# A change to a kernel

A Trainium2 kernel in Tile. Each change is traced through the code before it is run; then its result is given, and at the end why.

## The inputs

From the reference program:

~~~python
D_MODEL = 2048
BATCH = 1
SEQ = 512
DEPTH = 1
CHUNK = 64
N_META = 16
PAD_LEAD = CHUNK - N_META
EPS = 1e-6
SSD_HEADS = 32
SSD_HEAD_DIM = 64
D_SSD = SSD_HEADS * SSD_HEAD_DIM
SSD_GROUPS = 8
SSD_HEADS_PER_GROUP = SSD_HEADS // SSD_GROUPS
D_STATE = 128
CONV_WIDTH = 4
D_CONV = D_SSD + 2 * SSD_GROUPS * D_STATE
ATT_Q_HEADS = 16
ATT_KV_HEADS = 4
ATT_REP = ATT_Q_HEADS // ATT_KV_HEADS
ATT_HEAD_DIM = 64
D_ATT = ATT_Q_HEADS * ATT_HEAD_DIM
D_KV = ATT_KV_HEADS * ATT_HEAD_DIM
WINDOW = 128
WINDOW_CHUNKS = WINDOW // CHUNK
BAND = (WINDOW_CHUNKS + 1) * CHUNK
ROPE_THETA = 10000.0
D_MIX = D_SSD + D_ATT
D_IN_PROJ = D_SSD + D_CONV + SSD_HEADS + D_ATT + 2 * D_KV + D_ATT
kernel_name = "hymba_ssd_swa_sink_streaming_layer"
_drawn_inputs = setup_inputs
def setup_inputs(seed: int = 0) -> dict:
    key = jax.random.key(seed)
    ks = jax.random.split(key, 14)
    f32 = jnp.float32
    x = jax.random.normal(ks[0], (BATCH, SEQ, D_MODEL), f32)
    meta_tokens = jax.random.normal(ks[1], (N_META, D_MODEL), f32)
    norm_pre_w = 1.0 + 0.01 * jax.random.normal(ks[2], (DEPTH, D_MODEL), f32)
    w_in = jax.random.normal(ks[3], (DEPTH, D_MODEL, D_IN_PROJ), f32) * D_MODEL ** -0.5
    conv_w = jax.random.normal(ks[4], (DEPTH, CONV_WIDTH, D_CONV), f32) * CONV_WIDTH ** -0.5
    conv_b = 0.02 * jax.random.normal(ks[5], (DEPTH, D_CONV), f32)
    dt0 = jnp.exp(jax.random.uniform(ks[6], (DEPTH, SSD_HEADS), f32,
                                     minval=math.log(1e-3), maxval=math.log(1e-1)))
    dt_bias = dt0 + jnp.log(-jnp.expm1(-dt0))
    a_log = jnp.log(jax.random.uniform(ks[7], (DEPTH, SSD_HEADS), f32, minval=1.0, maxval=16.0))
    d_skip = 1.0 + 0.01 * jax.random.normal(ks[8], (DEPTH, SSD_HEADS), f32)
    ssd_norm_w = 1.0 + 0.01 * jax.random.normal(ks[9], (DEPTH, D_SSD), f32)
    attn_sinks = 0.5 * jax.random.normal(ks[10], (DEPTH, ATT_Q_HEADS), f32)
    w_out = jax.random.normal(ks[11], (DEPTH, D_MIX, D_MODEL), f32) * D_MIX ** -0.5
    norm_post_w = 1.0 + 0.01 * jax.random.normal(ks[12], (DEPTH, D_MODEL), f32)
    return {"x": x, "meta_tokens": meta_tokens, "norm_pre_w": norm_pre_w, "w_in": w_in,
            "conv_w": conv_w, "conv_b": conv_b, "dt_bias": dt_bias, "a_log": a_log,
            "d_skip": d_skip, "ssd_norm_w": ssd_norm_w, "attn_sinks": attn_sinks,
            "w_out": w_out, "norm_post_w": norm_post_w}
def setup_inputs(seed=0):
    import zlib
    import numpy as np
    out = dict(_drawn_inputs(seed))
    spreads = {}
    factors = {'norm_pre_w': 5.152,
     'd_skip': 64.0,
     'ssd_norm_w': 63.424,
     'attn_sinks': 8.0,
     'norm_post_w': 46.9,
     'conv_b': 8.0}
    for name, (base, spread) in spreads.items():
        noise = np.random.default_rng([zlib.crc32(name.encode()), seed]).standard_normal(out[name].shape)
        drawn = base * np.exp(spread * noise) if base else spread * noise
        out[name] = __import__('jax').numpy.asarray(drawn.astype(out[name].dtype))
    for name, factor in factors.items():
        out[name] = (out[name] * factor).astype(out[name].dtype)
    return out
~~~

## The kernel

This version passes the check below.

~~~python
from contextlib import ExitStack
import concourse.bass as bass
import concourse.tile as tile
from concourse import mybir
from concourse._compat import with_exitstack
F32 = mybir.dt.float32
F32R = mybir.dt.float32r
AF = mybir.ActivationFunctionType
ALU = mybir.AluOpType
AX = mybir.AxisListType
PSUM = bass.MemoryType.PSUM
DRAM = bass.MemoryType.DRAM
P = 128
D = 2048
NM = 16
S = 512
T = NM + S
NKT = D // P
NT = S // P
HB = NM + 256
NH = 32
EPS = 1e-6
N_TILES = 68
NKO = 24
NST = 2
KH = NKO // 2
X_ROW = 576
C_ID, C_UC, C_MID, C_MSK, C_UM = 0, 128, 256, 384, 512
C_COS, C_SIN = 528, 528 + T
C_TOT = 528 + 2 * T
P_CW, P_CB, P_NW, P_DS, P_SK, P_DTB, P_AL = 0, 128, 160, 176, 192, 200, 232
P_TOT = 264
PM_X, PM_W, PM_TOT = 128, 384, 640
GROUP = [[("x", 0), ("z", 0), ("x", 1), ("z", 1)]] * 7 + [[("x", 0), ("x", 1), ("z", 0), ("z", 1)]]
@with_exitstack
def hybrid_layer(ctx, tc, x, pre, npre, w_in, w_dt, par, w_out, npost, cst, out):
    nc = tc.nc
    def sb(name, bufs=1, **kw):
        return tc.tile_pool(name=name, bufs=bufs, **kw)
    cpool = ctx.enter_context(sb("consts"))
    wpool = ctx.enter_context(sb("weights"))
    mapool = ctx.enter_context(sb("mix_att"))
    pj = ctx.enter_context(tc.tile_pool(name="pj", bufs=4, space=PSUM))
    wk = ctx.enter_context(tc.tile_pool(name="wk", bufs=4, space=PSUM))
    dpool = ctx.enter_context(tc.tile_pool(name="dram", bufs=1, space=DRAM))
    gap = ctx.enter_context(sb("gap", side="right"))
    gap.tile([P, 72], F32, name="gap")
    xpool = tc.alloc_tile_pool(name="xT", bufs=1)
    vpool = tc.alloc_tile_pool(name="conv", bufs=1)
    def bank(pool, name):
        return pool.tile([P, 512], F32, tag="b", name=name)
    ident = cpool.tile([P, P], F32, name="ident")
    nc.sync.dma_start(ident, cst[:, C_ID:C_ID + P])
    kc = cpool.tile([P, C_COS - C_UC], F32, name="kc")
    pr = cpool.tile([P, P_TOT], F32, name="pr")
    cw = pr[:, P_CW:P_CW + P].rearrange("p (a b) -> p a b", b=4)
    cb = cpool.tile([P, 32], F32, name="cb")
    hw = cpool.tile([P, 16], F32, name="hw")
    epsc = cpool.tile([P, 1], F32, name="epsc")
    nc.vector.memset(epsc, EPS)
    clock = [0.0]
    tasks = []
    def wake():
        while True:
            due = [t for t in tasks if t[0] <= clock[0]]
            if not due:
                return
            t = min(due, key=lambda v: v[0])
            tasks.remove(t)
            step(t[1])
    def step(gen):
        try:
            d = next(gen)
            tasks.append((clock[0] + d, gen))
        except StopIteration:
            pass
    def spawn(gen, delay=0.0):
        tasks.append((clock[0] + delay, gen))
    def tick(us):
        clock[0] += us
        wake()
    def pe(us):
        clock[0] += us
    NCI = 2 * N_TILES
    NCH = NCI + 7 * KH
    wsum = dpool.tile([4, 2, KH // 2, P, 1024], F32, name="wsum")
    def w_block(rows, cols):
        return w_out[2 * cols:2 * cols + 2, rows * KH // 2:(rows + 1) * KH // 2]
    W_SRC = [w_block(0, 0), wsum[1], w_block(1, 0), wsum[0], wsum[2], w_block(1, 1), wsum[3]]
    staged, ready = {}, {}
    pools = {}
    nload, nsplit = [0], [0]
    def load(upto):
        while nload[0] < min(upto, NCH):
            n = nload[0]
            if n % 4 > 1 and "o" in pools:
                st = pools["o"].tile([P, 1024], F32, tag="st", bufs=2, name=f"st{n}")
            else:
                st = wpool.tile([P, 1024], F32, tag="st", bufs=NST, name=f"st{n}")
            if n < NCI:
                src = w_in[n // 2, :, 1024 * (n % 2):1024 * (n % 2 + 1)]
            else:
                m = (n - NCI) % KH
                src = W_SRC[(n - NCI) // KH][m % 2, m // 2]
            nc.sync.dma_start(st, src)
            staged[n] = st
            nload[0] += 1
    def split_w(upto):
        while nsplit[0] < min(upto, NCH):
            n = nsplit[0]
            st = staged.pop(n)
            hi = wpool.tile([P, 1024], F32R, tag="hi", bufs=3, name=f"hi{n}")
            lo = wpool.tile([P, 1024], F32R, tag="lo", bufs=3, name=f"lo{n}")
            nc.scalar.copy(hi, st)
            nc.vector.tensor_tensor(lo, st, hi.bitcast(F32), ALU.subtract)
            ready[n] = (hi, lo)
            nsplit[0] += 1
    def use(n):
        split_w(n + (2 if n == NCI else 3))
        load(n + 3 + (4 if "o" in pools else NST))
        return ready.pop(n)
    wi = [0]
    xhg, xlg = [], []
    xpool.tile([P, 112], F32, name="xgap")
    for q in range(4):
        for xs_, nm in ((xhg, "xh"), (xlg, "xl")):
            xs_.append(xpool.tile([P, 4, X_ROW], F32R, name=f"{nm}{q}")[:, :, 0:T])
    xh = [xhg[k // 4][:, k % 4, :] for k in range(NKT)]
    xl = [xlg[k // 4][:, k % 4, :] for k in range(NKT)]
    def k_step(pieces, wh, wl, k):
        terms = ((wh, xh), (wh, xl), (wl, xh))
        if wi[0] == N_TILES and k == NKT - 1:
            terms = (terms[0], terms[2], terms[1])
        for j, (wt, xt) in enumerate(terms):
            for ps, a, b in pieces:
                nc.tensor.matmul(ps, wt, xt[k][:, a:b], start=(k == 0 and j == 0), stop=(k == NKT - 1 and j == 2))
    def banks(i, full):
        if full == "tail":
            return [(bank(pj, f"pa{i}")[:, 0:HB - 12], 12, HB), (bank(pj, f"pb{i}")[:, 0:T - HB], HB, T)]
        if full:
            return [(bank(pj, f"pa{i}")[:, 0:HB], 0, HB), (bank(pj, f"pb{i}")[:, 0:T - HB], HB, T)]
        return [(bank(pj, f"pa{i}"), NM, T)]
    def project(full):
        i = wi[0]
        wi[0] += 1
        pieces = banks(i, full)
        for h in range(2):
            hi, lo = use(2 * i + h)
            for kk in range(8):
                k_step(pieces, hi[:, kk * P:(kk + 1) * P], lo[:, kk * P:(kk + 1) * P], 8 * h + kk)
                tick(0.675 if full else 0.648)
        return pieces
    dtT = vpool.tile([P, T], F32, tag="xs", bufs=2, name="dtT")[0:NH, :]
    ones = cpool.tile([P, P], F32R, name="ones")
    nc.vector.memset(ones.bitcast(F32), 1.0)
    HALVES = (slice(0, 1024), slice(1024, D))
    with sb("pro", side="right") as pp:
        nwr = pp.tile([1, D], F32, name="nwr")
        nc.scalar.dma_start(nwr, npre.unsqueeze(0))
        pm = pp.tile([P, PM_TOT], F32, name="pm0")
        nc.sync.dma_start(pm, pre)
        nw = pp.tile([P, D], F32, name="nw")
        wd = pp.tile([P, NKT * NH], F32, name="wd")
        wdh = pp.tile([P, NKT, 2 * NH], F32R, name="wdh")
        ss = [pp.tile([P, 2], F32, name=f"ss{j}") for j in range(NT + 1)]
        nc.scalar.activation(ss[4][:, 0:1], epsc, AF.Sqrt)
        xts = {}
        for j in range(1, NT + 1):
            xts[j] = pp.tile([P, D], F32, name=f"x{j}")
            for cs in HALVES:
                nc.sync.dma_start(xts[j][:, cs], x[(j - 1) * P:j * P, cs])
            if j == 2:
                nc.sync.dma_start(wd, w_dt)
                load(NST)
        nc.sync.dma_start(pr, par)
        nc.sync.dma_start(kc, cst[:, C_UC:C_COS])
        def stats(j):
            junk = pp.tile([P, 1024], F32, tag="jk", bufs=1, name=f"jk{j}")
            for h, cs in enumerate(HALVES):
                nc.scalar.activation(junk, xts[j][:, cs], AF.Square, accum_out=ss[j][:, h:h + 1])
                if h == 0:
                    nc.scalar.activation(ss[j][:, 0:1], ss[j][:, 0:1], AF.Identity, bias=epsc, scale=1.0 / D)
            nc.scalar.activation(ss[j][:, 1:2], ss[j][:, 1:2], AF.Sqrt, bias=ss[j][:, 0:1], scale=1.0 / D)
        def norm(j, hs=(0, 1)):
            if 0 in hs:
                nc.vector.reciprocal(ss[j][:, 1:2], ss[j][:, 1:2])
            for cs in [HALVES[h] for h in hs]:
                xt = xts[j][:, cs]
                nc.vector.scalar_tensor_tensor(xt, xt, ss[j][:, 1:2], nw[:, cs], ALU.mult, ALU.mult)
        turned = {}
        def turn(j, qs, pool=wk):
            for q in qs:
                tp = turned[j, q] = bank(pool, f"xt{j}_{q}").rearrange("p (k t) -> p k t", t=P)
                for kk in range(4):
                    k = 4 * q + kk
                    nc.tensor.transpose(tp[:, kk, :], xts[j][:, k * P:(k + 1) * P], ident)
        def turn_meta():
            tp = bank(pj, "xt0")
            for b in range(2):
                nc.tensor.transpose(tp[:, b * P:(b + 1) * P], pm[:, PM_X + b * P:PM_X + (b + 1) * P], ident)
            tv = tp[:, 0:2 * P].rearrange("p (b t s) -> p b t s", b=2, s=8)
            for q in range(4):
                for b in range(2):
                    turned[0, q, b] = tv[:, b, :, 2 * q:2 * q + 2].rearrange("p t s -> p s t")
        def evac(j, qs, hi):
            c0, c1 = (NM + (j - 1) * P, NM + j * P) if j else (0, NM)
            for q in qs:
                parts = [(turned[j, q], slice(0, 4))] if j else [(turned[0, q, b], slice(b, 4, 2)) for b in range(2)]
                for tv, ks in parts:
                    dh = xhg[q][:, ks, c0:c1]
                    if hi:
                        (nc.scalar.copy if j else nc.vector.tensor_copy)(dh, tv)
                    else:
                        nc.vector.tensor_tensor(xlg[q][:, ks, c0:c1], tv, dh.bitcast(F32), ALU.subtract)
        def dt_half(half):
            a, b = ((0, HB), (HB, T))[half]
            pd = bank(pj, f"pdt{half}")[0:2 * NH, 0:b - a]
            steps = [(1, k) for k in range(12)] + [(0, k) for k in range(4)] + [(1, k) for k in range(12, 15)]
            steps += [(0, k) for k in range(4, 16)] + [(1, 15)]
            for n, (h, k) in enumerate(steps):
                if h:
                    nc.tensor.matmul(pd, wdh[:, k, :], xh[k][:, a:b], start=(n == 0), stop=(n == 31))
                else:
                    nc.tensor.matmul(pd[0:NH], wdh[:, k, 0:NH], xl[k][:, a:b], start=False, stop=False)
            return pd
        def dt_sum(half, pd):
            a, b = ((0, HB), (HB, T))[half]
            nc.scalar.copy(dtT[:, a:b], pd[NH:2 * NH])
            nc.vector.tensor_tensor(dtT[:, a:b], dtT[:, a:b], pd[0:NH], ALU.add)
        def k_half(half, ks):
            for k in ks:
                hi, lo = kt0[k // 8]
                kk = k % 8
                k_step(pieces0[half:half + 1], hi[:, kk * P:(kk + 1) * P], lo[:, kk * P:(kk + 1) * P], k)
        def warm(pool, n):
            wp = bank(pool, "warm")
            for _ in range(n):
                nc.tensor.matmul(wp[:, 0:P], ident, ident, start=True, stop=True)
        def high(n):
            hi = wpool.tile([P, 1024], F32R, tag="hi", bufs=3, name=f"hi{n}")
            nc.scalar.copy(hi, staged[n])
            return hi
        def low(n, hi):
            lo = wpool.tile([P, 1024], F32R, tag="lo", bufs=3, name=f"lo{n}")
            nc.vector.tensor_tensor(lo, staged.pop(n), hi.bitcast(F32), ALU.subtract)
            nsplit[0] = n + 1
            ready[n] = (hi, lo)
        def weights_row(c):
            wb = bank(wk, f"nw{c}")
            cs = slice(c * 512, (c + 1) * 512)
            nc.tensor.matmul(wb, ones[0:1, :].bitcast(F32), nwr[:, cs], start=True, stop=True)
            nc.vector.tensor_copy(nw[:, cs], wb)
        ET = mybir.EngineType
        with tc.manual_schedule(engines={ET.PE, ET.Activation, ET.DVE, ET.Pool}):
            weights_row(0)
            junk = pp.tile([P, 1024], F32, tag="jk", bufs=1, name="jk0")
            nc.scalar.activation(junk[:, 0:256], pm[:, PM_X:PM_X + 256], AF.Square, accum_out=ss[0][:, 0:1])
            weights_row(1)
            sp = bank(pj, "ms0")
            nc.tensor.matmul(sp[:, 0:1], pm[:, 0:P], ss[0][:, 0:1], start=True, stop=True)
            nc.scalar.activation(ss[0][:, 1:2], sp[:, 0:1], AF.Sqrt, bias=epsc, scale=1.0 / D)
            weights_row(2)
            nc.vector.reciprocal(ss[0][:, 1:2], ss[0][:, 1:2])
            x0 = pm[:, PM_X:PM_X + 256]
            nc.vector.scalar_tensor_tensor(x0, x0, ss[0][:, 1:2], pm[:, PM_W:PM_W + 256], ALU.mult, ALU.mult)
            stats(1)
            norm(1, (0,))
            weights_row(3)
            turn_meta()
            norm(1, (1,))
            evac(0, range(4), True)
            stats(2)
            turn(1, (0, 1))
            warm(pj, 2)
            turn(1, (2, 3))
            evac(1, range(4), True)
            wdv = wd.rearrange("p (k c) -> p k c", c=NH)
            nc.scalar.copy(wdh[:, :, 0:NH], wdv)
            norm(2)
            warm(pj, 6)
            turn(2, (0, 1, 2), pj)
            evac(0, range(4), False)
            evac(1, range(4), False)
            turn(2, (3,))
            evac(2, range(4), True)
            nc.vector.tensor_tensor(wdh[:, :, NH:2 * NH], wdv, wdh[:, :, 0:NH].bitcast(F32), ALU.subtract)
            warm(wk, 8)
            evac(2, range(4), False)
            h0 = high(0)
            low(0, h0)
            stats(3)
            norm(3)
            h1 = high(1)
            stats(4)
            low(1, h1)
            load(2 + NST)
            norm(4)
            pd0 = dt_half(0)
            pieces0 = banks(0, True)
            kt0 = [ready.pop(0), ready.pop(1)]
            k_half(0, range(6))
            turn(3, range(4))
            evac(3, range(4), True)
            k_half(0, range(6, 12))
            evac(3, range(4), False)
            turn(4, (0, 1))
            k_half(0, range(12, 16))
            turn(4, (2, 3))
            evac(4, range(4), True)
            evac(4, range(4), False)
            dt_sum(0, pd0)
            nc.vector.tensor_scalar(pr[:, P_CW:P_CW + P], pr[:, P_CW:P_CW + P], 0.5, None, ALU.mult)
            nc.vector.tensor_scalar(cb, pr[:, P_CB:P_CB + 32], 0.5, None, ALU.mult)
            nc.vector.tensor_scalar(hw, pr[:, P_NW:P_NW + 16], 0.5, None, ALU.mult)
            split_w(3)
            load(3 + NST)
            k_half(1, range(16))
            dt_sum(1, dt_half(1))
        wi[0] = 1
    NJ = NT + 1
    W5 = NJ * NH
    dt = cpool.tile([P, NJ, NH], F32, name="dt")
    dtm = cpool.tile([NM, NH], F32, name="dtm")
    acs = cpool.tile([P, NT * NH], F32, name="acs")
    dte = cpool.tile([P, NT, NH], F32, name="dte")
    cdec = cpool.tile([P, NT * NH], F32, name="cdec")
    scr = dpool.tile([2, NH, NT, P], F32, name="scr")
    mix = [None] * NKO
    ap = tc.alloc_tile_pool(name="att", bufs=1, side="right", reuse_waits="tile")
    rt = ap.tile([P, 2 * T], F32, name="rt")
    nc.sync.dma_start(rt, cst[:, C_COS:C_TOT])
    cos, sin = rt[:, 0:T], rt[:, T:2 * T]
    def steps():
        sp = ap
        tp = bank(wk, "dtp")
        for j in range(NT):
            nc.tensor.transpose(tp[:, j * NH:(j + 1) * NH], dtT[:, NM + j * P:NM + (j + 1) * P], ident[0:NH, 0:NH])
        nc.tensor.transpose(tp[0:NM, NT * NH:W5], dtT[:, 0:NM], ident[0:NH, 0:NH])
        pe(0.3)
        xr = sp.tile([P, NJ, NH], F32, name="xr")
        nc.vector.memset(xr, 0.0)
        bias = pr[:, P_DTB:P_DTB + NH]
        nc.vector.tensor_tensor(xr[:, 0:NT, :], tp[:, 0:NT * NH].rearrange("p (j h) -> p j h", h=NH),
                                bias.unsqueeze(1).to_broadcast([P, NT, NH]), ALU.add)
        nc.vector.tensor_tensor(xr[0:NM, NT, :], tp[0:NM, NT * NH:W5], bias[0:NM], ALU.add)
        u = sp.tile([P, NJ, NH], F32, name="u")
        w = sp.tile([P, NJ, NH], F32, tag="w", bufs=1, name="w")
        lw = sp.tile([P, NJ, NH], F32, name="lw")
        ea = sp.tile([P, NH], F32, name="ea")
        nc.vector.scalar_tensor_tensor(u, xr, -1.0, xr, ALU.mult, ALU.min)
        nc.scalar.activation(u, u, AF.Exp)
        nc.scalar.activation(ea, pr[:, P_AL:P_AL + NH], AF.Exp)
        nc.vector.tensor_scalar(w, u, 1.0, None, ALU.add)
        nc.scalar.activation(lw, w, AF.Ln)
        nc.vector.scalar_tensor_tensor(u, w, -1.0, u, ALU.add, ALU.subtract)
        nc.vector.reciprocal(w, w)
        nc.vector.tensor_tensor(u, u, w, ALU.mult)
        nc.vector.tensor_tensor(lw, lw, u, ALU.subtract)
        nc.vector.scalar_tensor_tensor(dt, xr, 0.0, lw, ALU.max, ALU.add)
        da = sp.tile([P, NJ, NH], F32, tag="w", bufs=1, name="da")
        nc.vector.scalar_tensor_tensor(da, dt, -1.0, ea.unsqueeze(1).to_broadcast([P, NJ, NH]), ALU.mult, ALU.mult)
        yield 14.0
        daf = da.rearrange("p j h -> p (j h)")
        cm = bank(wk, "cm")
        nc.tensor.matmul(cm[:, 0:P], kc[:, C_UC - P:C_UC - P + P], daf[:, 0:P], start=True, stop=True)
        nc.tensor.matmul(cm[:, P:2 * P], kc[:, C_MID - P:C_MID - P + P], daf[:, 0:P], start=True, stop=True)
        nc.tensor.matmul(cm[:, 2 * P:3 * P], ones.bitcast(F32), daf[:, 0:P], start=True, stop=True)
        nc.tensor.matmul(cm[0:NM, 3 * P:3 * P + NH], kc[0:NM, C_UM - P:C_UM - P + NM], daf[0:NM, P:W5], start=True, stop=True)
        pe(0.9)
        nc.vector.tensor_copy(acs, cm[:, 0:P])
        mid = sp.tile([P, P], F32, name="mid")
        nc.scalar.copy(mid, cm[:, P:2 * P])
        nc.scalar.activation(cdec, cm[:, 2 * P:3 * P], AF.Exp)
        en = sp.tile([P, P], F32, tag="en", bufs=1, name="en")
        nc.vector.tensor_tensor(en, cm[:, 2 * P:3 * P], mid, ALU.subtract)
        nc.vector.tensor_tensor(en, en, acs, ALU.subtract)
        nc.scalar.activation(dte.rearrange("p j h -> p (j h)"), en, AF.Exp)
        nc.scalar.activation(dtm, cm[0:NM, 3 * P:3 * P + NH], AF.Exp)
        nc.vector.tensor_tensor(dtm, dtm, dt[0:NM, NT, :], ALU.mult)
        ec = sp.tile([P, P], F32, tag="en", bufs=1, name="ec")
        nc.vector.tensor_tensor(ec, acs, mid, ALU.add)
        nc.scalar.activation(ec, ec, AF.Exp)
        yield 8.0
        tr = bank(wk, "tr")
        nc.tensor.transpose(tr[:, 0:P], acs, ident)
        nc.tensor.transpose(tr[:, P:2 * P], ec, ident)
        pe(0.25)
        rows = sp.tile([P, 2, P], F32, name="rows")
        nc.vector.tensor_copy(rows.rearrange("p a l -> p (a l)"), tr[:, 0:2 * P])
        yield 3.0
        for j in range(NT):
            nc.sync.dma_start(scr[:, :, j, :].rearrange("a h l -> h a l"), rows[j * NH:(j + 1) * NH])
    kh = ap.tile([P, 4, T], F32R, name="kh")
    kl = ap.tile([P, 4, T], F32R, name="kl")
    vt = ap.tile([P, NT, 256], F32, name="vt")
    vm = ap.tile([NM, 256], F32, name="vm")
    pbuf = ap.tile([P, 8, 256], F32, name="pbuf")
    pbv = pbuf.rearrange("p (j c) k -> p j c k", c=2)
    nc.vector.memset(pbv[:, 0, 0, 80:144], 0.0)
    nc.vector.memset(pbv[:, 1:4, 0, 192:256], 0.0)
    nc.vector.memset(pbv[:, 1:4, 1, 0:64], 0.0)
    def rope(pieces, dst, name):
        base = pieces[0][1]
        for ps, a, b in pieces:
            n = b - a
            sw = ap.tile([P, 512], F32, tag="sw", bufs=1, name=f"sw{name}{a}")
            for r0, r1 in ((0, 32), (32, 0), (64, 96), (96, 64)):
                nc.scalar.copy(sw[r0:r0 + 32, 0:n], ps[r1:r1 + 32, :])
            d = dst[:, a - base:b - base]
            nc.vector.tensor_tensor(d, ps, cos[:, a:b], ALU.mult)
            nc.vector.tensor_tensor(sw[:, 0:n], sw[:, 0:n], sin[:, a:b], ALU.mult)
            nc.vector.tensor_tensor(d, d, sw[:, 0:n], ALU.add)
    def keys(t, pieces):
        kr = ap.tile([P, T], F32, tag="kr", bufs=1, name=f"kr{t}")
        rope(pieces, kr, f"k{t}")
        for hh in range(2):
            src = kr[64 * hh:64 * hh + 64, :]
            g = 2 * t + hh
            own = kh[64 * hh:64 * hh + 64, g, :]
            for half in (hh, 1 - hh):
                rows = slice(64 * half, 64 * half + 64)
                nc.scalar.activation(kh[rows, g, :], src, AF.Copy, scale=0.125)
            for half in range(2):
                rows = slice(64 * half, 64 * half + 64)
                nc.vector.scalar_tensor_tensor(kl[rows, g, :], src, 0.125, own.bitcast(F32),
                                               ALU.mult, ALU.subtract)
    def values(t, pieces):
        vv = ap.tile([P, T], F32, tag="kr", bufs=1, name=f"vv{t}")
        for ps, a, b in pieces:
            nc.scalar.copy(vv[:, a:b], ps)
        yield 6.0
        tp = bank(wk, f"vtp{t}")
        for j in range(NT):
            nc.tensor.transpose(tp[:, j * P:(j + 1) * P], vv[:, NM + j * P:NM + (j + 1) * P], ident)
        tq = bank(wk, f"vtq{t}")
        nc.tensor.transpose(tq[0:NM, 0:P], vv[:, 0:NM], ident)
        pe(0.5)
        nc.vector.tensor_copy(vt[:, :, t * P:(t + 1) * P], tp.rearrange("p (j c) -> p j c", c=P))
        nc.vector.tensor_copy(vm[:, t * P:(t + 1) * P], tq[0:NM, 0:P])
    def weight_sums():
        w11, w12, w21, w22 = [w_block(r, c) for r in range(2) for c in range(2)]
        moves = [((0, w12, None), (2, w22, None)), ((0, w11, ALU.add), (2, w12, ALU.add)),
                 ((1, wsum[2], None),), ((1, w11, ALU.add),), ((3, wsum[1], None),), ((3, w21, ALU.add),)]
        for c in range(0, KH // 2, 2):
            for mv in moves:
                for d, src, op in mv:
                    for b in range(2):
                        kw = {} if op is None else {"accum_op": op}
                        nc.gpsimd.dma_start(wsum[d, b, c:c + 2], src[b, c:c + 2], max_dma_last_dim=4096, **kw)
                yield 14.0
    spawn(weight_sums(), 6.0)
    keys(0, pieces0)
    spawn(steps(), 3.0)
    keys(1, project(True))
    spawn(values(0, project(True)))
    wake()
    spawn(values(1, project(True)))
    wake()
    gates = {}
    def attend(hp, pieces):
        kv = hp // 2
        qr = ap.tile([P, S], F32, tag="qr", bufs=1, name=f"qr{hp}")
        rope(pieces, qr, f"q{hp}")
        qs = ap.tile([P, 8, 2, 64], F32R, tag="qs", bufs=1, name=f"qs{hp}")
        for hh in range(2):
            own = slice(64 * hh, 64 * hh + 64)
            oth = slice(64 - 64 * hh, 128 - 64 * hh)
            qv = qr[own, :].rearrange("p (c t) -> p c t", t=64)
            nc.scalar.copy(qs[own, :, hh, :], qv)
            nc.vector.tensor_tensor(qs[oth, :, hh, :], qv, qs[own, :, hh, :].bitcast(F32), ALU.subtract)
        yield 10.0
        sink = pr[:, P_SK + hp:P_SK + hp + 1]
        mx = ap.tile([P, 8], F32, tag="mx", bufs=2, name=f"mx{hp}")
        ng = ap.tile([P, 8], F32, tag="ng", bufs=2, name=f"ng{hp}")
        sm = ap.tile([P, 8], F32, tag="sm", bufs=2, name=f"sm{hp}")
        es = ap.tile([P, 8], F32, tag="es", bufs=2, name=f"es{hp}")
        def span(i):
            if i < 2:
                return 0, (80, 144)[i], 0
            o = 64 * (i % 2)
            return o, o + 192, NM + (i // 2 - 1) * P + o
        for j in range(NT):
            sv = bank(wk, f"sc{hp}_{j}").rearrange("p (c k) -> p c k", c=2)
            for c in range(2):
                o0, o1, t0 = span(2 * j + c)
                lq = qs[:, 2 * j + c].rearrange("p h t -> p (h t)")
                nc.tensor.matmul(sv[:, c, o0:o1], lq, kh[:, kv, t0:t0 + o1 - o0], start=True, stop=False)
                nc.tensor.matmul(sv[:, c, o0:o1], lq, kl[:, kv, t0:t0 + o1 - o0], start=False, stop=True)
            pe(0.43)
            for i in (2 * j, 2 * j + 1):
                o0, o1, _ = span(i)
                nc.vector.tensor_reduce(mx[:, i:i + 1], sv[:, i % 2, o0:o1], AX.X, ALU.max)
            nc.vector.tensor_scalar(ng[:, 2 * j:2 * j + 2], mx[:, 2 * j:2 * j + 2], sink, -1.0, ALU.max, ALU.mult)
            for i in (2 * j, 2 * j + 1):
                o0, o1, _ = span(i)
                nc.scalar.activation(pbuf[:, i, o0:o1], sv[:, i % 2, o0:o1], AF.Exp, bias=ng[:, i:i + 1],
                                     accum_out=sm[:, i:i + 1])
        nc.scalar.activation(es, ng, AF.Exp, bias=sink)
        nc.vector.tensor_tensor(sm, sm, es, ALU.add)
        nc.vector.reciprocal(sm, sm)
        for i in range(8):
            o0, o1, _ = span(i)
            nc.vector.tensor_scalar(pbuf[:, i, o0:o1], pbuf[:, i, o0:o1], sm[:, i:i + 1], None, ALU.mult)
        yield 9.0
        pts = []
        tm = bank(wk, f"ptm{hp}")
        for sl in range(2):
            nc.tensor.transpose(tm[0:NM, sl * P:(sl + 1) * P], pbuf[:, sl, 0:16], ident)
        pm = ap.tile([NM, 2, 2, 64], F32, tag="pm", bufs=1, name=f"pm{hp}")
        nc.vector.tensor_copy(pm.rearrange("p a b c -> p (a b c)"), tm[0:NM, 0:2 * P])
        for kt in range(NT):
            nsl = 4 if kt < NT - 1 else 2
            tp = bank(wk, f"ptp{hp}_{kt}")
            for sl in range(nsl):
                i = 2 * kt + sl
                src = pbuf[:, i, 16:144] if i < 2 else (pbuf[:, i, 128:256] if sl < 2 else pbuf[:, i, 0:128])
                nc.tensor.transpose(tp[:, sl * P:(sl + 1) * P], src, ident)
            pe(0.11 * nsl)
            pt = ap.tile([P, 4, 2, 64], F32, tag="pt", bufs=4, name=f"pt{hp}_{kt}")
            nc.scalar.copy(pt.rearrange("p a b c -> p (a b c)")[:, 0:nsl * P], tp[:, 0:nsl * P])
            pts.append(pt)
            if kt % 2:
                yield 1.5
        yield 2.0
        av = bank(wk, f"av{hp}")
        for j in range(NT):
            terms = []
            for h in range(2):
                cs = slice(kv * 64, kv * 64 + 64)
                prev = (vm[:, cs], pm[:, :, h, :]) if j == 0 else (vt[:, j - 1, cs], pts[j - 1][:, 2:4, h, :])
                terms.append((prev, (vt[:, j, cs], pts[j][:, 0:2, h, :])))
            for s_ in range(2):
                for h in range(2):
                    lt, rh = terms[h][s_]
                    nc.tensor.matmul(av[h * 64:h * 64 + 64, j * P:(j + 1) * P], lt, rh,
                                     start=(s_ == 0), stop=(s_ == 1))
        pe(2.2)
        while hp not in gates:
            yield 1.0
        if hp % 2 == 0:
            mix[hp // 2] = mapool.tile([P, 2, S], F32, tag="m", bufs=4, name=f"ma{hp}")
        m = mix[hp // 2][:, hp % 2]
        nc.vector.scalar_tensor_tensor(m, av, 0.5, gates[hp], ALU.mult, ALU.mult)
    for hp in range(8):
        spawn(attend(hp, project(False)))
        wake()
        gp = project(False)[0][0]
        gs = ap.tile([P, S], F32, tag="gs", bufs=2, name=f"gs{hp}")
        th = ap.tile([P, S], F32, tag="gt", bufs=1, name=f"gt{hp}")
        nc.scalar.activation(th, gp, AF.Tanh, scale=0.5)
        nc.vector.scalar_tensor_tensor(gs, th, 1.0, gp, ALU.add, ALU.mult)
        gates[hp] = gs
    ub = [vpool.tile([P, T + 3], F32, name=f"ub{i}") for i in range(2)]
    for t in ub:
        nc.vector.memset(t[:, 0:3], 0.0)
    nconv = [0]
    def conv(pieces, ct, tag, bufs, c0=0):
        uu = ub[nconv[0] % 2]
        nconv[0] += 1
        for ps, a, b in pieces:
            nc.scalar.copy(uu[:, 3 + a:3 + b], ps)
        dst = vpool.tile([P, T], F32, tag=tag, bufs=bufs, name=f"cv{ct}")
        th = vpool.tile([P, T], F32, tag="th", bufs=1, name=f"ct{ct}")
        d, n = dst[:, c0:T], T - c0
        nc.vector.tensor_scalar(d, uu[:, 3 + c0:3 + T], cw[:, ct, 3:4], cb[:, ct:ct + 1], ALU.mult, ALU.add)
        for tap in (2, 1, 0):
            nc.vector.scalar_tensor_tensor(d, uu[:, tap + c0:tap + T], cw[:, ct, tap:tap + 1], d, ALU.mult, ALU.add)
        nc.scalar.activation(th[:, 0:n], d, AF.Tanh)
        nc.vector.scalar_tensor_tensor(d, th[:, 0:n], 1.0, d, ALU.add, ALU.mult)
        return dst
    acsv = acs.rearrange("p (j h) -> p j h", h=NH)
    cdv = cdec.rearrange("p (j h) -> p j h", h=NH)
    def open_pools():
        ap.release()
        pools["y"] = tc.alloc_tile_pool(name="mix_y", bufs=1, side="right", reuse_waits="tile")
        pools["s"] = tc.alloc_tile_pool(name="ssd", bufs=1, side="right", reuse_waits="tile")
    grp = {}
    def cb_task(g, bT, cT):
        spool = pools["s"]
        cbp = bank(wk, f"cbp{g}")
        btp = bank(wk, f"btp{g}")
        bmp = bank(wk, f"bmp{g}")
        for j in range(NT):
            cs = slice(NM + j * P, NM + (j + 1) * P)
            nc.tensor.matmul(cbp[:, j * P:(j + 1) * P], bT[:, cs], cT[:, cs], start=True, stop=True)
        for j in range(NT):
            cs = slice(NM + j * P, NM + (j + 1) * P)
            nc.tensor.transpose(btp[:, j * P:(j + 1) * P], bT[:, cs], ident)
        nc.tensor.transpose(bmp[0:NM, 0:P], bT[:, 0:NM], ident)
        pe(1.4)
        cbm = spool.tile([P, NT, P], F32, tag="cbm", bufs=1, name=f"cbm{g}")
        nc.vector.tensor_tensor(cbm, cbp.rearrange("p (j l) -> p j l", l=P),
                                kc[:, C_MSK - P:C_MSK - P + P].unsqueeze(1).to_broadcast([P, NT, P]), ALU.mult)
        bt = spool.tile([P, NT, P], F32, tag="bt", bufs=1, name=f"bt{g}")
        nc.scalar.copy(bt.rearrange("p j n -> p (j n)"), btp)
        bm = spool.tile([NM, P], F32, tag="bm", bufs=1, name=f"bm{g}")
        nc.vector.tensor_copy(bm, bmp[0:NM, 0:P])
        grp[g] = (cbm, bt, bm)
        return
        yield
    rows_of, gate_of, unit = {}, {}, {}
    def row_load(u_):
        rows_of[u_] = []
        for h in range(2):
            R = pools["s"].tile([P, NT, P], F32, tag="R", bufs=4, name=f"R{u_}_{h}")
            nc.gpsimd.dma_start(R, scr[0, 2 * u_ + h].partition_broadcast(P))
            rows_of[u_].append(R)
    def row_task(u_):
        h0 = 2 * u_
        rr = rows_of[u_]
        yield 5.0
        for h in range(2):
            R = rr[h]
            for j in range(NT):
                nc.vector.tensor_scalar(R[:, j, :], R[:, j, :], acsv[:, j, h0 + h:h0 + h + 1], 0.0,
                                        ALU.subtract, ALU.min)
            nc.scalar.activation(R, R, AF.Exp)
    def unit_task(u_, xs, cT):
        spool = pools["s"]
        g, ct = divmod(u_, 2)
        h0 = 2 * u_
        mm = rows_of.pop(u_)
        if u_ < 15:
            row_load(u_ + 1)
        yield 2.5
        cbm, bt, bm = grp[g]
        for h in range(2):
            nc.vector.tensor_tensor(mm[h], mm[h], cbm, ALU.mult)
        yield 9.0
        xp = bank(wk, f"xp{u_}")
        for j in range(NT):
            nc.tensor.transpose(xp[:, j * P:(j + 1) * P], xs[:, NM + j * P:NM + (j + 1) * P], ident)
        xm = bank(wk, f"xm{u_}")
        nc.tensor.transpose(xm[0:NM, 0:P], xs[:, 0:NM], ident)
        pe(0.55)
        xmd = spool.tile([NM, 2, 64], F32, tag="xmd", bufs=1, name=f"xmd{u_}")
        nc.vector.tensor_tensor(xmd, xm[0:NM, 0:P].rearrange("p (h c) -> p h c", c=64),
                                dtm[:, h0:h0 + 2].unsqueeze(2).to_broadcast([NM, 2, 64]), ALU.mult)
        xd = spool.tile([P, NT, 2, 64], F32, tag="xd", bufs=1, name=f"xd{u_}")
        nc.vector.tensor_tensor(xd, xp.rearrange("p (j h c) -> p j h c", h=2, c=64),
                                dt[:, 0:NT, h0:h0 + 2].unsqueeze(3).to_broadcast([P, NT, 2, 64]), ALU.mult)
        xe = spool.tile([P, NT - 1, 2, 64], F32, tag="xe", bufs=1, name=f"xe{u_}")
        nc.gpsimd.tensor_tensor(xe, xd[:, 0:NT - 1],
                                dte[:, 0:NT - 1, h0:h0 + 2].unsqueeze(3).to_broadcast([P, NT - 1, 2, 64]), ALU.mult)
        ev = spool.tile([P, NT, P], F32, tag="ev", bufs=2, name=f"ev{u_}")
        for h in range(2):
            nc.gpsimd.dma_start(ev[64 * h:64 * h + 64], scr[1, h0 + h].partition_broadcast(64))
        yield 3.0
        yd = bank(wk, f"yd{u_}")
        for j in range(NT):
            for h in range(2):
                nc.tensor.matmul(yd[64 * h:64 * h + 64, j * P:(j + 1) * P], xd[:, j, h, :], mm[h][:, j, :],
                                 start=True, stop=True)
        pe(1.1)
        yy = spool.tile([P, S], F32, tag="yy", bufs=2, name=f"yy{u_}")
        nc.vector.scalar_tensor_tensor(yy, xs[:, NM:T], pr[:, P_DS + u_:P_DS + u_ + 1], yd, ALU.mult, ALU.add)
        yield 1.5
        stp = bank(wk, f"stp{u_}")
        nc.tensor.matmul(stp[:, 0:P], bm, xmd.rearrange("p h c -> p (h c)"), start=True, stop=True)
        for j in range(NT - 1):
            nc.tensor.matmul(stp[:, (j + 1) * P:(j + 2) * P], bt[:, j, :],
                             xe[:, j].rearrange("p h c -> p (h c)"), start=True, stop=True)
        pe(0.9)
        st = spool.tile([P, NT, 2, 64], F32, tag="sta", bufs=1, name=f"sta{u_}")
        spv = stp.rearrange("p (j h c) -> p j h c", h=2, c=64)
        nc.vector.tensor_copy(st[:, 0], spv[:, 0])
        for j in range(NT - 1):
            for h in range(2):
                nc.vector.scalar_tensor_tensor(st[:, j + 1, h, :], st[:, j, h, :], cdv[:, j, h0 + h:h0 + h + 1],
                                               spv[:, j + 1, h, :], ALU.mult, ALU.add)
        yield 8.0
        yo = bank(wk, f"yo{u_}")
        for j in range(NT):
            nc.tensor.matmul(yo[:, j * P:(j + 1) * P], st[:, j].rearrange("p h c -> p (h c)"),
                             cT[:, NM + j * P:NM + (j + 1) * P], start=True, stop=True)
        pe(0.9)
        evf = ev.rearrange("p j l -> p (j l)")
        nc.vector.tensor_tensor(evf, yo, evf, ALU.mult)
        nc.vector.tensor_tensor(yy, yy, evf, ALU.add)
        while u_ not in gate_of:
            yield 0.7
        nc.vector.tensor_tensor(yy, yy, gate_of.pop(u_), ALU.mult)
        sq = spool.tile([P, S], F32, tag="sq", bufs=2, name=f"sq{u_}")
        nc.scalar.activation(sq, yy, AF.Square, scale=0.5)
        unit[u_] = (yy, sq)
        if ct == 0:
            return
        y0, sq0 = unit.pop(u_ - 1)
        nc.vector.tensor_tensor(sq, sq0, sq, ALU.add)
        sh = spool.tile([P, S], F32R, tag="sq", bufs=2, name=f"sh{g}")
        sl = spool.tile([P, S], F32R, tag="zs", bufs=1, name=f"sl{g}")
        nc.scalar.copy(sh, sq)
        nc.vector.tensor_tensor(sl, sq, sh.bitcast(F32), ALU.subtract)
        yield 9.5
        msp = bank(wk, f"ms{g}")
        nc.tensor.matmul(msp, ones, sh, start=True, stop=False)
        nc.tensor.matmul(msp, ones, sl, start=False, stop=True)
        pe(0.45)
        sq = spool.tile([P, S], F32, tag="sq", bufs=2, name=f"rs{g}")
        nc.scalar.activation(sq, msp, AF.Sqrt, bias=epsc, scale=1.0 / 256)
        nc.vector.reciprocal(sq, sq)
        mix[4 + g] = pools["y"].tile([P, 2, S], F32, tag="m", bufs=8, name=f"my{g}")
        for v, yt in ((u_ - 1, y0), (u_, yy)):
            nc.vector.scalar_tensor_tensor(mix[4 + g][:, v % 2], yt, hw[:, v:v + 1], sq, ALU.mult, ALU.mult)
    for g in range(8):
        cT = conv(project("tail"), 24 + g, "cT", 2, NM)
        if g == 0:
            while any(True for _ in tasks):
                clock[0] = min(t[0] for t in tasks)
                wake()
            open_pools()
            row_load(0)
        bT = conv(project(True), 16 + g, "bT", 1)
        spawn(cb_task(g, bT, cT), 11.0)
        for kind, ct in GROUP[g]:
            u_ = 2 * g + ct
            if kind == "x":
                spawn(row_task(u_), 3.0)
                xs = conv(project(True), u_, "xs", 2)
                spawn(unit_task(u_, xs, cT), 0.0)
                wake()
                continue
            zp = project(False)[0][0]
            if u_ == 15:
                th = pools["s"].tile([P, S], F32, tag="sq", bufs=2, name=f"zt{u_}")
            else:
                th = vpool.tile([P, T], F32, tag="th", bufs=1, name=f"zt{u_}")
            nc.scalar.activation(th[:, 0:S], zp, AF.Tanh, scale=0.5)
            zs = pools["s"].tile([P, S], F32, tag="zs", bufs=1, name=f"zs{u_}")
            nc.vector.scalar_tensor_tensor(zs, th[:, 0:S], 1.0, zp, ALU.add, ALU.mult)
            gate_of[u_] = zs
    assert wi[0] == N_TILES
    vpool.release()
    xpool.release()
    pools["o"] = o1 = ctx.enter_context(sb("o1", reuse_waits="tile"))
    LO, HI = slice(0, 256), slice(256, 512)
    NP = KH // 2
    s1, s2 = [None] * NP, [None] * NP
    def sums(i):
        h1, h2 = mix[i], mix[NP + i]
        s1[i] = o1.tile([P, 2, 256], F32, name=f"s1_{i}")
        s2[i] = o1.tile([P, 2, 256], F32, name=f"s2_{i}")
        nc.vector.tensor_tensor(s1[i], h2[:, :, HI], h1[:, :, HI], ALU.subtract)
        nc.vector.tensor_tensor(s2[i], s1[i], h1[:, :, LO], ALU.add)
    def held(p, i):
        h1, h2 = mix[i], mix[NP + i]
        if p == 1:
            sums(i)
        elif p == 4:
            nc.vector.tensor_tensor(h1[:, :, HI], h1[:, :, LO], h1[:, :, HI], ALU.subtract)
        elif p == 5:
            nc.vector.tensor_tensor(s2[i], s2[i], h2[:, :, LO], ALU.subtract)
        src = (h1[:, :, LO], s2[i], h2[:, :, LO], s1[i], h1[:, :, HI], s2[i], h2[:, :, HI])[p]
        ah = o1.tile([P, 2, 256], F32R, tag="ah", bufs=9, name=f"ah{p}_{i}")
        al = o1.tile([P, 2, 256], F32R, tag="al", bufs=9, name=f"al{p}_{i}")
        nc.scalar.copy(ah, src)
        nc.vector.tensor_tensor(al, src, ah.bitcast(F32), ALU.subtract)
        return ah, al
    ops = {}
    with tc.high_priority(offset=400):
        ops[0] = held(0, 0)
    npw = o1.tile([P, D], F32, name="npw")
    nc.sync.dma_start(npw, npost.partition_broadcast(P))
    ssq = o1.tile([P, NT, 4], F32, name="ssq")
    uu, vv, oo, xr, rs = {}, {}, {}, {}, {}
    def o_tile(name):
        return pools["c"].tile([P, S], F32, name=name)
    def weigh(t, b, src):
        n = b if t < 2 else (0, 3, 1, 2)[b]
        jk = o1.tile([P, S], F32, tag="jk", bufs=1, name=f"jk{t}_{b}")
        nc.scalar.activation(jk, src, AF.Square, accum_out=ssq[:, t, n:n + 1])
        nc.vector.tensor_tensor(oo[t, b], src, npw[:, b * 512:(b + 1) * 512], ALU.mult)
    def residual(t):
        pool, nb = (mapool, 4) if t < 2 else (pools["y"], 8)
        for h in range(2):
            xq = pool.tile([P, 2, S], F32, tag="m", bufs=nb, name=f"xr{t}_{h}")
            nc.sync.dma_start(xq.rearrange("p a b -> p (a b)"), x[t * P:(t + 1) * P, h * 1024:(h + 1) * 1024])
            xr[t, 2 * h], xr[t, 2 * h + 1] = xq[:, 0], xq[:, 1]
    def finish(t, last):
        nc.scalar.activation(rs[t][:, 1:2], ssq[:, t, 3:4], AF.Sqrt, bias=rs[t][:, 0:1], scale=1.0 / D)
        nc.vector.reciprocal(rs[t][:, 1:2], rs[t][:, 1:2])
        for b in [b for b in range(4) if b != last] + [last]:
            nc.vector.scalar_tensor_tensor(oo[t, b], oo[t, b], rs[t][:, 1:2], xr[t, b], ALU.mult, ALU.add)
            nc.sync.dma_start(out[t * P:(t + 1) * P, b * 512:(b + 1) * 512], oo[t, b])
    def presum(t):
        rs[t] = o1.tile([P, 2], F32, tag="ors", bufs=4, name=f"ors{t}")
        nc.vector.tensor_reduce(rs[t][:, 0:1], ssq[:, t, 0:3], AX.X, ALU.add)
        nc.vector.tensor_scalar(rs[t][:, 0:1], rs[t][:, 0:1], 1.0 / D, EPS, ALU.mult, ALU.add)
    def done(p, t, b, ps):
        if p == 0:
            if "c" not in pools:
                assert not tasks
                pools["s"].release()
                pools["c"] = tc.alloc_tile_pool(name="o2", bufs=1, side="right", reuse_waits="tile")
            oo[t, b] = o_tile(f"c11_{t}_{b}")
            nc.scalar.copy(oo[t, b], ps)
        elif p == 1:
            uu[t, b] = o_tile(f"u{t}_{b}")
            nc.vector.tensor_tensor(uu[t, b], ps, oo[t, b], ALU.subtract)
        elif p == 2:
            c = oo[t, b]
            nc.vector.tensor_tensor(c, ps, c, ALU.add)
            weigh(t, b, c)
        elif p == 3:
            vv[t, b] = o_tile(f"v{t}_{b}")
            nc.vector.tensor_tensor(vv[t, b], uu[t, b], ps, ALU.subtract)
        elif p == 4:
            c = oo[t + 2, b + 2] = o_tile(f"c22_{t}_{b}")
            nc.vector.tensor_tensor(c, vv[t, b], ps, ALU.subtract)
            nc.vector.tensor_tensor(uu[t, b], ps, uu[t, b], ALU.subtract)
            weigh(t + 2, b + 2, c)
        elif p == 5:
            if b == 1:
                presum(t)
            c = oo[t, b + 2] = vv[t, b]
            nc.vector.tensor_tensor(c, c, ps, ALU.subtract)
            weigh(t, b + 2, c)
            if b == 1:
                finish(t, 3)
        else:
            if b == 1:
                presum(t + 2)
            c = oo[t + 2, b] = uu[t, b]
            nc.vector.tensor_tensor(c, ps, c, ALU.add)
            weigh(t + 2, b, c)
            if b == 1:
                finish(t + 2, 1)
    tb = [(t, b) for t in range(2) for b in range(2)]
    for p in range(7):
        pss = {v: bank((pj, wk)[p % 2], f"po{p}_{v[0]}{v[1]}") for v in tb}
        last = 3 if p == 6 else 1
        order = [(i, t) for i in range(KH - last) for t in range(2)]
        order += [(i, t) for t in range(2) for i in range(KH - last, KH)]
        wts = {}
        for i, t in order:
            if i not in wts:
                wts[i] = use(NCI + p * KH + i)
                if i % 2 == 0:
                    n = p * NP + i // 2
                    for m in range(n + 1, min(n + 3, 7 * NP)):
                        if m not in ops:
                            ops[m] = held(m // NP, m % NP)
                if p == 5 and i in (0, 2):
                    residual(i // 2)
                if p == 6 and i in (2, 4):
                    residual(1 + i // 2)
            hi, lo = wts[i]
            ah, al = ops[p * NP + i // 2]
            b = i % 2
            cs = slice(t * P, (t + 1) * P)
            for kk in range(2):
                ws = slice(kk * 512, (kk + 1) * 512)
                for j, (a, w_) in enumerate(((ah, hi), (ah, lo), (al, hi))):
                    nc.tensor.matmul(pss[t, b], a[:, kk, cs], w_[:, ws], start=(i < 2 and kk == 0 and j == 0),
                                     stop=(i >= KH - 2 and kk == 1 and j == 2))
                tick(0.68)
            if i >= KH - 2:
                done(p, t, b, pss[t, b])
    pools["c"].release()
    pools["y"].release()
def _constants():
    import numpy as np
    c = np.zeros((P, C_TOT), np.float32)
    i = np.arange(P)
    c[:, C_ID:C_ID + P] = np.eye(P)
    before = (i < 64).astype(np.float32)
    c[:, C_UC:C_UC + P] = (i[:, None] <= i[None, :]).astype(np.float32) - before[:, None]
    c[:, C_MID:C_MID + P] = before[:, None]
    c[:, C_MSK:C_MSK + P] = i[:, None] <= i[None, :]
    c[:NM, C_UM:C_UM + NM] = i[:NM, None] > i[None, :NM]
    inv = (10000.0 ** (-np.arange(32, dtype=np.float64) / 32)).astype(np.float32)
    ang = (np.arange(T, dtype=np.float32)[None, :] * inv[:, None]).astype(np.float64)
    sgn = np.where((i // 32) % 2 == 0, -1.0, 1.0)
    c[:, C_COS:C_COS + T] = np.cos(ang)[i % 32]
    c[:, C_SIN:C_SIN + T] = np.sin(ang)[i % 32] * sgn[:, None]
    return c
def kernel(**inputs):
    import numpy as np
    import concourse.bacc as bacc
    from concourse.bass_utils import run_bass_kernel_spmd
    a = {k: np.asarray(v) for k, v in inputs.items()}
    w = a["w_in"][0]
    cols = [np.arange(7200 + 128 * t, 7328 + 128 * t) for t in range(4)]
    for hp in range(8):
        cols.append(np.arange(6176 + 128 * hp, 6304 + 128 * hp))
        cols.append(np.arange(7712 + 128 * hp, 7840 + 128 * hp))
    for g in range(8):
        cols.append(np.arange(2048 + 3072 + 128 * g, 2048 + 3072 + 128 * (g + 1)))
        cols.append(np.arange(2048 + 2048 + 128 * g, 2048 + 2048 + 128 * (g + 1)))
        for kind, ct in GROUP[g]:
            u = 2 * g + ct + 16 * (kind == "x")
            cols.append(np.arange(128 * u, 128 * (u + 1)))
    wv = w.reshape(NKT, P, -1)
    w_in = np.stack([wv[:, :, c[0]:c[-1] + 1].transpose(1, 0, 2).reshape(P, NKT * P) for c in cols])
    w_dt = wv[:, :, 6144:6176].transpose(1, 0, 2).reshape(P, NKT * NH)
    order = list(range(16, 24)) + list(range(16))
    w_out = a["w_out"][0].reshape(NKO, P, 4, 512)[order].reshape(NKO // 2, 2, P, 4, 512)
    w_out = w_out.transpose(3, 0, 2, 1, 4).reshape(4, NKO // 2, P, 1024)
    par = np.concatenate([
        a["conv_w"][0].reshape(4, 32, P).transpose(2, 1, 0).reshape(P, P),
        a["conv_b"][0].reshape(32, P).T,
        a["ssd_norm_w"][0].reshape(16, P).T,
        np.repeat(a["d_skip"][0], 64).reshape(16, P).T,
        np.repeat(a["attn_sinks"][0], 64).reshape(8, P).T,
        np.broadcast_to(a["dt_bias"][0], (P, NH)),
        np.broadcast_to(a["a_log"][0], (P, NH)),
    ], axis=1)
    i = np.arange(P) // 8
    pre = np.concatenate([(i[:, None] == i[None, :]).astype(np.float32), a["meta_tokens"].reshape(P, 256),
                          np.tile(a["norm_pre_w"][0].reshape(8, 256), (16, 1))], axis=1)
    arrs = {"x": a["x"][0], "pre": pre, "npre": a["norm_pre_w"][0], "w_in": w_in, "w_dt": w_dt,
            "par": par, "w_out": w_out, "npost": a["norm_post_w"][0], "cst": _constants()}
    nc = bacc.Bacc("TRN2", target_bir_lowering=False, num_devices=1)
    arrays, args = {}, []
    for name, v in arrs.items():
        v = np.ascontiguousarray(v)
        arrays[f"in_{name}"] = v
        args.append(nc.dram_tensor(f"in_{name}", v.shape, mybir.dt.from_np(v.dtype), kind="ExternalInput").ap())
    args.append(nc.dram_tensor("out_0", (S, D), F32, kind="ExternalOutput").ap())
    with tile.TileContext(nc) as tc:
        hybrid_layer(tc, *args)
    r = run_bass_kernel_spmd(nc, [arrays], core_ids=[0])
    return r.results[0]["out_0"].reshape(1, S, D)
~~~

## The check

Each version is built for the chip and then run in the instruction-level simulator with its race detector on. The run must end, and the outputs must be finite and agree with the reference within bounds. A version can fail by a data race, a semaphore race, a deadlock, NaN or inf, wrong values, a read of memory that it has not written, or a refusal by the build. The simulator fills memory that was never written with NaN and refuses most reads of bytes that still belong to an earlier tile. Tile gives a tile its slot at its first write; tiles of one tag take their slots in the order in which the code first writes them, while other ready work may be reordered; a deadlock over slots is found when the kernel is built. The race detector takes semaphore waits and drains, with what follows from them, as order. Queue order serves between TensorE's matmuls and transposes, except in the row-tile case below; on another engine it does not order a compute instruction's write after an earlier compute instruction's read, whatever the distance. It also counts as data races, when nothing orders them, two engines on one PSUM bank and 32-partition quadrant, reads included; two matmuls from different row tiles of one tiling mode into one bank and quadrant; and two Pool instructions in which different Q7 cores both read or both write the same 16 partitions, the cores being counted from each operand's start partition. A wait on an engine's compute instruction covers its earlier compute instructions. Most reads of SBUF or PSUM bytes last written under another tensor's name are refused, padding included.

## Change 1, to the kernel above

~~~diff
--- before.py
+++ after.py
@@ -438,16 +438,21 @@
         nc.vector.tensor_copy(vt[:, :, t * P:(t + 1) * P], tp.rearrange("p (j c) -> p j c", c=P))
         nc.vector.tensor_copy(vm[:, t * P:(t + 1) * P], tq[0:NM, 0:P])
     def weight_sums():
-        w11, w12, w21, w22 = [w_block(r, c) for r in range(2) for c in range(2)]
-        moves = [((0, w12, None), (2, w22, None)), ((0, w11, ALU.add), (2, w12, ALU.add)),
-                 ((1, wsum[2], None),), ((1, w11, ALU.add),), ((3, wsum[1], None),), ((3, w21, ALU.add),)]
-        for c in range(0, KH // 2, 2):
-            for mv in moves:
-                for d, src, op in mv:
-                    for b in range(2):
-                        kw = {} if op is None else {"accum_op": op}
-                        nc.gpsimd.dma_start(wsum[d, b, c:c + 2], src[b, c:c + 2], max_dma_last_dim=4096, **kw)
-                yield 14.0
+        w11, w12, w21, w22 = [w_block(r, q) for r in range(2) for q in range(2)]
+        for n in range(2 * KH):
+            at = (n // 2 % 2, n // 4, slice(None), slice(512 * (n % 2), 512 * (n % 2) + 512))
+            ta, tb_, tc_, td, te = [vpool.tile([P, T], F32, tag=tag, bufs=bufs, name=f"ws{n}_{m}")[:, 0:512]
+                                    for m, (tag, bufs) in enumerate((("cT", 2), ("cT", 2), ("bT", 1), ("xs", 2), ("xs", 2)))]
+            for to, fr in ((ta, w11), (tb_, w12), (td, w22), (tc_, w21)):
+                nc.gpsimd.dma_start(to, fr[at])
+            yield 4.5
+            nc.vector.tensor_tensor(te, ta, tb_, ALU.add)
+            nc.vector.tensor_tensor(td, td, tb_, ALU.add)
+            nc.vector.tensor_tensor(tb_, td, ta, ALU.add)
+            nc.vector.tensor_tensor(tc_, tc_, tb_, ALU.add)
+            for m, fr in enumerate((te, tb_, td, tc_)):
+                nc.gpsimd.dma_start(wsum[m][at], fr)
+            yield 5.3
     spawn(weight_sums(), 6.0)
     keys(0, pieces0)
     spawn(steps(), 3.0)
~~~

### Trace

1. The diff has one hunk, in `weight_sums`.
   - The block views become `w_block(r, q)`, still unpacked as w11, w12, w21, w22.
   - The accumulating DRAM DMAs are replaced by 24 trips. Each has five `vpool` tiles (tag cT twice, bT once, xs twice), four Pool-queue loads into four of them, four DVE adds and four stores into `wsum`.
   - The yields change from 14.0 to 4.5 and 5.3.

2. Indices. `w_block` gives [2, 6, 128, 1024], and so does each `wsum[m]`. `at` is (n//2%2, n//4, all, 512 columns).
   - n=0: (0, 0, 0:512). n=11: (1, 2, 512:1024). n=23: (1, 5, 512:1024).
   - 2·6·2 = 24 cells, each met once. A tile view is [128, 512] of [128, 528], which matches. All in bounds.

3. Values.
   - Old: wsum0 = w12+w11, wsum2 = w22+w12, wsum1 = wsum2+w11, wsum3 = wsum1+w21.
   - New: te = w11+w12; td = w22+w12; tb_ = td+w11; tc_ = w21+tb_. The store order (te, tb_, td, tc_) maps to 0, 1, 2, 3.
   - tb_ is overwritten only after te and td have read it, and Tile orders that write after those reads. The results equal the old ones up to rounding.

4. Legality. The adds are fp32, SBUF to SBUF, all from partition 0. The loads and stores are plain HBM/SBUF DMAs with 2 KiB runs. The old accumulating DMAs were the case the Trainium skill, "DMA: Bandwidth & Descriptors", restricts to the Pool queue, and none remain. The tags already exist at [128, 528] fp32 with the same bufs, so there is no growth.

5. Does te collide with `dtT`, which holds one xs slot? dtT's last readers are the transposes in `steps()`, traced at clock 3.375. td0 takes the other slot at about 6.4, and te0 is first written about 4.7 later, needing dtT's release. Those transposes depend on nothing from `weight_sums`. Closed. Later, td(n+1) and te(n+1) wait for the stores of te(n) and td(n), each earlier in code.

6. Can the tiles outlive the attention phase? `cT = conv(project("tail"), ...)` for g=0 comes before the drain of tasks. If a trip's ta and tb_ were first written after that cT, tb_ would need the slot of the live cT. tc_ would be held waiting for tb_, and the bT convolution would wait for tc_ while cT's readers wait for bT: a deadlock. The clock decides, so it is run by hand.

7. K/V phase, ticks of 0.675. `steps` runs at 3.375 and adds 0.3.
   - n0 loads at 6.375, sums at 11.1. n1: 16.5 and 21.45. n2: 27.1 and 31.65.
   - Pe additions by then: 0.3, 0.9, 0.25, 0.5. The phase ends at 34.35.

8. Attention phase, ticks of 0.648. Each `attend` adds 1.72, 0.88, 0.66 and 2.2. Load times, with lateness from pe jumps carried:
   - n3 37.59, n4 48.46, n5 58.60, n6 68.55, n7 78.54, n8 89.33, n9 100.20.
   - n10 110.35, n11 120.31, n12 133.95, n13 143.90, n14 153.89, n15 165.98.
   - n16 176.59, n17 186.99, n18 196.94, n19 206.93, n20 218.37, n21 228.98, n22 239.38.
   - The last gate projection ends at 240.68.

9. Tail projection, ticks of 0.675. n22 sums at 244.05, due again at 249.353. attend7 adds 0.88 at 248.10. The next tick is 249.658, where n23's four loads are traced. The projection ends near 253.02. So the last ta and tb_ are first written about 3.4 clock units, five ticks, before the conv cT. The tie at 26.75 shifts early times by 0.25 at most, which is unlikely to consume that margin.

10. n23's adds are due at 254.158, after the conv is written, so they are traced in the drain. The conv's first cT write takes ta23's slot and waits for its release. Could this lock? The readers are te = ta+tb_ and tb_ = td+ta. They need ta, tb_, td and te's slot in xs, freed by a store of trip 22. None needs the conv's cT or anything from its DVE chain. The blocked DVE write is not ready while the adds are, and ready work may be reordered ahead. Within the tag the order is kept: ta23, tb_23, conv cT. No cycle.

11. The g=0 bT and first xs are written after the drain, so they follow tc_23, td23 and te23 in both code and tag order. Their slots free through n23's adds and stores.

12. Stale bytes. ws tiles are written and read in 0:512 only. The conv cT is written from column 16 to 528 and read from NM up. bT and xs are written in full. te is fully written by its add before its store. No read reaches another tile's bytes.

13. `wsum` readers. The first `wsum` load is DMA index NCI+12, well after the drain, by which the stores of all 24 trips have been traced, so Tile tracks a read after a write on the DRAM tile. All cells are written. Ordering comes from semaphores, which the DMA page requires because sharing a queue does not order two DMAs.

14. Pool queue. Loads of n+1 follow stores of n, which wait on the adds of n. `row_load(0)` follows the drain. Waits on that queue point backwards.

15. Weighing. Values, indices, space and initialisation close. The riskiest new access is the n23 first write of tag cT beside the g=0 convolution. It closes by the count in step 9 (249.66 before 253.02) and by the independence of the adds in step 10. The remaining doubt is the slim clock margin and the scheduler's handling of the slot wait. The forecast is a pass.

Verdict before the run: it passes the check (chance of passing: 80 in 100).

### Result

The version passed the check.

## Why change 1 passed

A near version deadlocked:

~~~text
DeadlockException: Deadlock detected!
Tile ws21_2_3455 (needed by I-3461, InstDMACopy from kernel.py::447) is waiting for a slot of tag 'bT' of pool 'conv' (bufs=1); all of that tag's slots are held by ws20_2_3438.
Tile xr0_0_10938 (needed by I-10939, InstDMACopy from kernel.py::782) is waiting for a slot of tag 'm' of pool 'mix_att' (bufs=4); all of that tag's slots are held by ma0_1467, ma2_2015, ma4_2572, ma6_3129.
Tile ws20_1_3437 (needed by I-3442, InstDMACopy from kernel.py::447) is waiting for a slot of tag 'cT' of pool 'conv' (bufs=2); all of that tag's slots are held by cv24_3410, ws20_0_3436.
[cut]
~~~

From that version to this one:

~~~diff
--- before.py
+++ after.py
@@ -446,5 +446,5 @@
             for to, fr in ((ta, w11), (tb_, w12), (td, w22), (tc_, w21)):
                 nc.gpsimd.dma_start(to, fr[at])
-            yield 5.0
+            yield 4.5
             nc.vector.tensor_tensor(te, ta, tb_, ALU.add)
             nc.vector.tensor_tensor(td, td, tb_, ALU.add)
@@ -453,5 +453,5 @@
             for m, fr in enumerate((te, tb_, td, tc_)):
                 nc.gpsimd.dma_start(wsum[m][at], fr)
-            yield 6.3
+            yield 5.3
     spawn(weight_sums(), 6.0)
     keys(0, pieces0)
~~~

The fragile place is tag 'cT', which has two slots in pool 'conv'. Each trip of `weight_sums` takes both, and `cT = conv(project("tail"), 24 + g, "cT", 2, NM)` takes one that must live through group 0. Trips are placed by the clock, and the g == 0 loop drains the remaining tasks after that conv.

In the near version, `yield 5.0` and `yield 6.3` make a trip 11.3 clock units. The name cv24_3410 precedes ws20_0_3436, so trip 20's tiles came after the conv. cv24 and ws20_0 held both slots, and ws20_1 waited. Without it the adds could not run, so ws20_2 kept the single 'bT' slot and ws21_2 waited. cv24's readers need the later bT conv, queued behind those tiles. That last link is read from the code and likely; the message is cut.

With `yield 4.5` and `yield 5.3` a trip is 9.8. By hand count, trip 23's loads are traced near 249.66 and the conv near 253.02. Of `weight_sums`, only trip 23's adds and stores fall in the drain, and they need nothing from cv24. The deciding rule is slot order by first write within a tag, given by the check's text. The message shows the deadlock that follows when the conv comes before a trip in that order.

On a chip. No chip run of this version is shown, and a pass in the simulator leaves that open.

The trace in hindsight. The forecast was right. Steps 6 and 9 decided it: the hazard was named and the clock run to the tail projection.

Step 9 is false in "five ticks". From 249.658 the remaining ticks are 250.333, 251.008 (then 0.66 is added), 252.343 and 253.018: four ticks. The gap of about 3.4 stands.

Step 9's "unlikely to consume that margin" for the tie at 26.75 was a guess. Step 10 leaned on the scheduler running ready adds past the blocked conv write. The pass settles both for this build, as well as dtT's release in step 5. The exact trace times were not printed by any run.

To carry over. When a clock-driven task borrows slots of a tag that a long-lived tile also takes, count the clock to see whether its last first writes precede that tile's. If they follow, check whether that tile's release depends on the borrowed slots.
